# A change to a kernel

A Trainium2 kernel in Tile. Each change is traced through the code before it is run; then its result is given, and at the end why.

## The inputs

From the reference program:

~~~python
D_MODEL = 1024
BATCH = 1
SEQ = 256
DEPTH = 1
M_HEADS = 4
M_HEAD_DIM = 128
M_WIDTH = M_HEADS * M_HEAD_DIM
M_CHUNK = 128
CONV_WIDTH = 4
N_HEADS = 8
N_KV_GROUPS = 2
N_REP = N_HEADS // N_KV_GROUPS
N_HEAD_DIM = 64
N_WIDTH = N_HEADS * N_HEAD_DIM
N_KV_WIDTH = N_KV_GROUPS * N_HEAD_DIM
CMP_BLOCK = 32
CMP_STRIDE = 16
CMP_HIDDEN = 2 * N_HEAD_DIM
SEL_BLOCK = 64
SEL_TOPK = 16
WINDOW = 512
NSA_Q_BLOCK = 64
REL_BUCKETS = 32
REL_MAX_DIST = 1024
N_BRANCH = 2
BRANCH_WIDTH = 512
D_FF = -(-8 * D_MODEL // (3 * 256)) * 256
RMS_EPS = 1e-6
BIG = 1e9
IN_SIZES = (M_WIDTH, M_WIDTH, M_WIDTH, M_WIDTH, M_HEADS, M_HEADS,
            N_WIDTH, 6 * N_KV_WIDTH, 3 * N_HEADS, N_BRANCH * D_MODEL)
D_IN_TOTAL = sum(IN_SIZES)
MEM_LEN = 256
EPS = 1e-6
GLA_HEADS = 4
GLA_DK = D_MODEL // 8
GLA_DV = D_MODEL // 4
GLA_GATE_RANK = 16
GLA_GATE_TEMP = 16.0
GLA_CHUNK = 64
DSA_HEADS = 8
DSA_KV_HEADS = 2
DSA_HEAD_DIM = 128
IDX_HEADS = 8
IDX_DIM = 64
IDX_TOPK_MAX = 256
Q_BLOCK = 128
def setup_inputs(seed=0):
    out = dict(first_inputs(seed))
    for name, value in second_inputs(seed + 1).items():
        if name != "x":
            out[name + "_2"] = value
    return out
def setup_inputs(seed=0):
    import zlib
    import numpy as np
    out = dict(_drawn_inputs(seed))
    spreads = {}
    factors = {'g_mlstm_head': 5.229,
     'g_mem_2': 8.0,
     'b_gla_a2_2': 3.368,
     'gla_norm_2': 45.553,
     'dsa_q_norm_2': 38.992,
     'dsa_k_norm_2': 35.07,
     'idx_k_norm_2': 19.335,
     'mem_q_norm_2': 8.0,
     'mem_k_norm_2': 8.0,
     'b_r1_2': 64.0,
     'b_r2_2': 48.096,
     'g_ffn_2': 8.0}
    for name, (base, spread) in spreads.items():
        noise = np.random.default_rng([zlib.crc32(name.encode()), seed]).standard_normal(out[name].shape)
        drawn = base * np.exp(spread * noise) if base else spread * noise
        out[name] = jnp.asarray(drawn.astype(out[name].dtype))
    for name, factor in factors.items():
        out[name] = (out[name] * factor).astype(out[name].dtype)
    return out
~~~

## The kernel

This version passes the check below. Parts that the changes do not touch are left out, as marked.

~~~python
import math
from contextlib import ExitStack
import concourse.bass as bass
import concourse.tile as tile
from concourse import mybir
from concourse._compat import with_exitstack
F32 = mybir.dt.float32
F16 = mybir.dt.float16
I32 = mybir.dt.int32
AF = mybir.ActivationFunctionType
OP = mybir.AluOpType
AX = mybir.AxisListType
PSUM = bass.MemoryType.PSUM
DRAM = bass.MemoryType.DRAM
T = 256
D = 1024
# ... lines 17 to 19 left out
SW = 512.0
SX = 16.0
# ... lines 22 to 26 left out
DX = 1.0 / (SW * SX)
# ... lines 28 to 31 left out
for _name, _k in (('g_mix', 8), ('g_ffn', 8), ('g_final', 8), ('g_mix2', 8), ('g_mem', 8), ('g_ffn2', 8),
                  ('b_nq', 4), ('b_kv', 4), ('b_qk', 8), ('b_mo', 4), ('b_merge', 16), ('conv', 32),
# ... lines 34 to 38 left out
ROWS = {'vsw': (0, 256), 'sm': (256, 32), 'fg': (288, 4), 'r': (292, 20)}
# ... lines 40 to 42 left out
        self.cm, self.bufs = pool, bufs
# ... lines 44 to 48 left out
    def tile(self, shape, dt, name, tag=None, bufs=None):
        kw = {}
        if tag is not None:
            kw["tag"] = tag
        if bufs or tag in self.bufs:
            kw["bufs"] = bufs or self.bufs[tag]
        return self.pool.tile(shape, dt, name=name, **kw)
OUT_SHAPE = (T, D)
@with_exitstack
def trunk_kernel(ctx, tc, ap, off, dump=None):
    nc = tc.nc
    V, S, PE, G = nc.vector, nc.scalar, nc.tensor, nc.gpsimd
    if dump is None:
        dump = lambda name, t: None
    const = ctx.enter_context(tc.tile_pool(name="const", bufs=1))
    wraw = ctx.enter_context(tc.tile_pool(name="wraw", bufs=3))
    wsp = ctx.enter_context(tc.tile_pool(name="wsp", bufs=3))
    act = ctx.enter_context(tc.tile_pool(name="act", bufs=1))
    gpool = ctx.enter_context(tc.tile_pool(name="gpool", bufs=2))
    wk = ctx.enter_context(TagPool(tc.tile_pool(name="wk", bufs=2), {"w1k": 7, "w2k": 4, "wh": 6}))
    sm = ctx.enter_context(tc.tile_pool(name="sm", bufs=2))
    pmm = ctx.enter_context(tc.tile_pool(name="pmm", bufs=2, space=PSUM))
# ... lines 71 to 73 left out
    def mm_ps():
        return pmm.tile([128, 512], F32, name="mm_ps")
    def at_ps():
        return pat.tile([128, 512], F32, name="at_ps")
    def sm_ps():
        return psm.tile([128, 512], F32, name="sm_ps")
    cols = const.tile([128, NCOL], F32, name="cols")
    nc.sync.dma_start(out=cols, in_=ap['cols'])
    memT = act.tile([128, 8, T], F32, name="memT", tag="R2")
    xT = act.tile([128, 8, T], F32, name="xT", tag="R1")
    rows = const.tile([128, NROW], F32, name="rows")
    def col(name, i=0, n=1):
        o = COLS[name][0] + i
        return cols[:, o:o + n]
    def row(name):
        o, n = ROWS[name]
        return rows[:, o:o + n]
    ident = const.tile([128, 128], F32, name="ident")
    ones = const.tile([128, 128], F32, name="ones")
    V.memset(ones, 1.0)
    G.affine_select(out=ident, in_=ones, pattern=[[1, 128]], compare_op=OP.is_equal, fill=0.0, base=0,
                    channel_multiplier=-1)
    cneg = const.tile([128, 128], F32, name="cneg")
    V.memset(cneg, 0.0)
    G.affine_select(out=cneg, in_=cneg, pattern=[[-1, 128]], compare_op=OP.is_ge, fill=NEG, base=0,
                    channel_multiplier=1)
    cpos = const.tile([128, 128], F32, name="cpos")
    V.memset(cpos, 0.0)
    G.affine_select(out=cpos, in_=cpos, pattern=[[1, 128]], compare_op=OP.is_ge, fill=-NEG, base=0,
                    channel_multiplier=-1)
    cbd = const.tile([128, 128], F32, name="cbd")
    G.affine_select(out=cbd, in_=ones, pattern=[[1, 128]], compare_op=OP.is_ge, fill=0.0, base=0,
                    channel_multiplier=-1)
    V.memset(cbd[0:64, 64:128], 0.0)
    rst = const.tile([128, T], F32, name="rst")
# ... lines 109 to 111 left out
    ident16 = const.tile([128, 128], F16, name="ident16")
    V.tensor_copy(ident16, ident)
    ones16 = const.tile([128, 128], F16, name="ones16")
    V.memset(ones16, 1.0)
    triu = const.tile([128, 128], F16, name="triu")
    G.affine_select(out=triu, in_=ones16, pattern=[[1, 128]], compare_op=OP.is_gt, fill=0.0, base=0,
                    channel_multiplier=-1)
    iota1 = const.tile([128, CAP], F32, name="iota1")
    G.iota(iota1, pattern=[[1, CAP]], base=1, channel_multiplier=0, allow_small_or_imprecise_dtypes=True)
    desc4 = const.tile([128, 2, 4], F32, name="desc4")
    G.iota(desc4, pattern=[[0, 2], [-1, 4]], base=4, channel_multiplier=0, allow_small_or_imprecise_dtypes=True)
    bd4 = const.tile([128, 4], F32, name="bd4")
# ... lines 124 to 127 left out
    def load_raw(name, c, slot=None, parts=1):
        o, nb = off[name]
        b0 = 16 * c
        n = min(16, nb - b0)
        if slot is None:
            raw = wraw.tile([128, 2048], F32, name="raw")
        else:
            raw = act.tile([128, 2048], F32, name="raw_" + slot, tag=slot)
        m = n * 128 // parts
        for i in range(parts):
            src = bass.AP(tensor=ws.tensor, offset=ws.offset + (o + b0) * 16384 + i * m,
                          ap=[[n * 128, 128], [1, m]])
            nc.sync.dma_start(out=raw[:, i * m:i * m + m], in_=src)
        return raw, n
    def wchunk(name, c, slot=None, rslot=None, parts=1, after=()):
        raw, n = load_raw(name, c, rslot, parts)
        if slot is None:
            hl = wsp.tile([128, 2, 2048], F16, name="whl")
        else:
            hl = act.tile([128, 2, 2048], F16, name="whl_" + slot, tag=slot)
        hi, lo = hl[:, 0], hl[:, 1]
        m = n * 128 // parts
        with ExitStack() as st:
          for i in after:
            st.enter_context(tc.issue_after(i.ins))
          for i in range(parts):
            p = slice(i * m, i * m + m)
            S.activation(out=hi[:, p], in_=raw[:, p], func=AF.Copy, scale=SW)
            V.scalar_tensor_tensor(lo[:, p], raw[:, p], SW, hi[:, p], op0=OP.mult, op1=OP.subtract)
        return hi, lo, n
    class Blocks:
        def __init__(self, name, c=0):
            self.name, self.c, self.cur, self.i = name, c, None, 0
        def next(self):
            if self.cur is None or self.i == self.cur[2]:
                self.cur = wchunk(self.name, self.c)
                self.c += 1
                self.i = 0
            s = slice(self.i * 128, self.i * 128 + 128)
            self.i += 1
            return self.cur[0][:, s], self.cur[1][:, s]
    def mtile(out, blk, x, k0, nk, first=True, last=True):
        xh, xl = x
        for k in range(nk):
            wh, wl = blk.next()
            PE.matmul(out, wh, xh[:, k0 + k], start=first and k == 0, stop=False)
            PE.matmul(out, wh, xl[:, k0 + k], start=False, stop=False)
            PE.matmul(out, wl, xh[:, k0 + k], start=False, stop=last and k == nk - 1)
    def mtiles(out, blk, xs, nk):
        for i in range(0, nk, 8):
            mtile(out, blk, xs[i // 8], 0, min(8, nk - i), first=i == 0, last=i + 8 >= nk)
    def projB(name, c, x, w=None):
        hi, lo, n = w or wchunk(name, c)
        w = n * 128 // 8
        hv = hi[:, :n * 128].rearrange("p (k c) -> p k c", k=8)
        lv = lo[:, :n * 128].rearrange("p (k c) -> p k c", k=8)
        xh, xl = x
        ps = mm_ps().rearrange("p (a c) -> p a c", a=2)
        for a in range(2):
            ts = slice(a * 128, a * 128 + 128)
            for k in range(8):
                PE.matmul(ps[:, a, :w], xh[:, k, ts], hv[:, k], start=k == 0, stop=False)
                PE.matmul(ps[:, a, :w], xh[:, k, ts], lv[:, k], start=False, stop=False)
                PE.matmul(ps[:, a, :w], xl[:, k, ts], hv[:, k], start=False, stop=k == 7)
        return ps[:, :, :w]
    def small_proj(wh, wl, c0, n, x):
        xh, xl = x
        ps = sm_ps()[:, :2 * n].rearrange("p (a c) -> p a c", a=2)
        for a in range(2):
            ts = slice(a * 128, a * 128 + 128)
            for k in range(8):
                h, l = wh[:, k, c0:c0 + n], wl[:, k, c0:c0 + n]
                PE.matmul(ps[:, a], xh[:, k, ts], h, start=k == 0, stop=False)
                PE.matmul(ps[:, a], xh[:, k, ts], l, start=False, stop=False)
                PE.matmul(ps[:, a], xl[:, k, ts], h, start=False, stop=k == 7)
        return ps
    def rsqrt(x, n):
        y = sm.tile([128, 16], F32, name="rs_y")[:, :n]
        t = sm.tile([128, 16], F32, name="rs_t")[:, :n]
# ... lines 207 to 212 left out
    def bcast(ps, c, n=128):
        PE.transpose(ps, c.to_broadcast([n, 128]), ident[:n, :n])
    def colsum(ps, parts):
        for i, p in enumerate(parts):
            PE.matmul(ps, p, ones[:p.shape[0], 0:1], start=i == 0, stop=i == len(parts) - 1)
    def split(src, hi, lo, scale, eng=V):
        S.activation(out=hi, in_=src, func=AF.Copy, scale=scale)
# ... lines 220 to 240 left out
    class Sumsq:
        def __init__(self, eng, tag="kvc"):
            self.eng, self.acc, self.ps, self.tag = eng, None, at_ps()[:, :2], tag
        def add(self, src, m, g=None):
            if self.acc is None:
                sq = self.acc = act.tile([128, 2, T], F32, name="sqa", tag=self.tag)
            else:
                sq = wk.tile([128, 2, T], F32, name="sq", tag="w2k")
            if g is None:
                S.activation(out=sq, in_=src[:, m:m + 2], func=AF.Square)
            else:
                for k in range(2):
                    S.activation(out=sq[:, k], in_=src[:, m + k], func=AF.Square, scale=g[:, m + k:m + k + 1])
            acc = self.acc
            if 0 < m < 6:
                self.eng.tensor_tensor(out=acc, in0=acc, in1=sq, op=OP.add)
            if m == 4:
                self.eng.tensor_tensor(out=acc[:, 0], in0=acc[:, 0], in1=acc[:, 1], op=OP.add)
            if m == 6:
                V.tensor_tensor(sq[:, 0], sq[:, 0], sq[:, 1], op=OP.add)
                V.tensor_tensor(sq[:, 0], sq[:, 0], acc[:, 0], op=OP.add)
                for a in range(2):
                    colsum(self.ps[:, a:a + 1], [sq[:, 0, a * 128:a * 128 + 128]])
        def done(self):
            return self.ps
        def all(self, src):
            for m in range(0, 8, 2):
                self.add(src, m)
            return self.done()
    def mean_rsqrt(ps, n, inv):
        x = sm.tile([128, 16], F32, name="ms")[:, :n]
        V.tensor_scalar(x, ps, inv, EPS, op0=OP.mult, op1=OP.add)
        return rsqrt(x, n)
    def log_sigmoid(z, out, p, n):
        a = wk.tile([128, T], F32, name="ls_a", tag="w1k")[:p, :n]
        S.activation(out=a, in_=z, func=AF.Abs)
        S.activation(out=a, in_=a, func=AF.Exp, scale=-1.0)
        S.activation(out=a, in_=a, func=AF.Ln, bias=1.0)
        V.scalar_tensor_tensor(out, z, 0.0, a, op0=OP.min, op1=OP.subtract)
    gs = const.tile([128, 6, 8], F32, name="gs")
    V.tensor_scalar(gs.rearrange("p g k -> p (g k)"), cols[:, 0:48], SX, None, op0=OP.mult)
    G_MIX, G_FFN, G_FIN, G_MIX2, G_MEM, G_FFN2 = (gs[:, i] for i in range(6))
    V.tensor_tensor(G_MIX2, G_MIX2, col('g_final', 0, 8), op=OP.mult)
    w_first = wchunk('memv', 0, parts=2)
    for i in range(2):
        nc.sync.dma_start(out=memT[:, 4 * i:4 * i + 4], in_=ap['memT'][:, 4 * i:4 * i + 4])
    mh = pair("mh", 8, tag="MH")
    for k in range(8):
        S.activation(out=mh[0][:, k], in_=memT[:, k], func=AF.Copy, scale=G_MEM[:, k:k + 1])
# ... lines 290 to 308 stand in the diff
    split(smw[:, :, :56], smh, sml, SW)
    wrg = const.tile([128, 8, 20], F32, name="wrg")
    for k in range(8):
        V.tensor_scalar(wrg[:, k], smw[:, k, 56:], col('g_ffn2', k), None, op0=OP.mult)
    oh = wk.tile([128, 512], F32, name="oh", tag="w2k")
    tab = sm.tile([128, 8], F32, name="tab", bufs=1)
    V.memset(oh, 0.0)
    V.memset(tab, 0.0)
    nc.sync.dma_start(out=oh[:33, :384], in_=ap['onehot'])
    nc.sync.dma_start(out=tab[:32], in_=ap['rel'])
    V.memset(tab[32:33], NEG)
    pe_ = at_ps()
    PE.matmul(pe_[:8, :384], tab, oh[:, :384], start=True, stop=True)
    e8 = wk.tile([8, 384], F32, name="e8", tag="w2k")
    S.activation(out=e8, in_=pe_[:8, :384], func=AF.Copy, scale=8.0)
    edr = dram.tile([8, 384], F32, name="edr")
    G.dma_start(out=edr, in_=e8)
    bt = act.tile([128, 8, T], F32, name="bt", tag="Q8")
# ... lines 327 to 367 stand in the diff
        k2 = wk.tile([128, 3, 272], F32, name="k2", tag="prt")
        V.memset(k2, 0.0)
        nc.sync.dma_start(out=k2[:, 2, 0:32:2], in_=ap['pe'][j])
        G.dma_start(out=k2[0:64, 0, :T], in_=kvc[0:64, j])
# ... lines 372 to 377 stand in the diff
                      start=k == 0, stop=k == 15)
        z = sm.tile([128, 45], F32, name="cz").rearrange("p (g c) -> p g c", g=3)
        V.tensor_copy(z[:, 2, 0:1], ps[:, 2, 0:1])
        V.tensor_scalar(z[:, 0:2], ps[:, 0:2], z[:, 2, 0:1], None, op0=OP.add)
        th = sm.tile([128, 2, 15], F32, name="cth")
        S.activation(out=th, in_=z[:, 0:2], func=AF.Tanh, scale=0.5)
        if j == 0:
            hd = sm.tile([128, 2, 15], F32, name="chd")
            V.scalar_tensor_tensor(hd, th, 1.0, z[:, 0:2], op0=OP.add, op1=OP.mult)
# ... lines 387 to 393 stand in the diff
            for r_ in range(4):
                V.scalar_tensor_tensor(hr[:, :, r_, :15], th, 1.0, z[:, 0:2], op0=OP.add, op1=OP.mult)
            ps = sm_ps()
            for g in range(2):
                PE.matmul(ps[:, 64 * g:64 * g + 64], hr[:, g].rearrange("p r c -> p (r c)"), wc2[:, 1],
                          start=True, stop=True)
            vc0 = sm.tile([128, 128], F32, name="vc0")
            S.activation(out=vc0, in_=ps[:, :128], func=AF.Copy, scale=0.5)
# ... lines 402 to 420 stand in the diff
        V.tensor_tensor(z, z, mx[:, :, None].to_broadcast([128, 8, nb]), op=OP.subtract)
        S.activation(out=z, in_=z, func=AF.Exp, scale=0.125)
        sx = sm.tile([128, 8], F32, name="csx")
        V.tensor_reduce(out=sx, in_=z, axis=AX.X, op=OP.add)
        V.tensor_scalar(sx, sx, 1e-30, None, op0=OP.max)
        V.reciprocal(out=sx, in_=sx)
        V.tensor_tensor(sx, sx, ngt[:, a, 0:24:3], op=OP.mult)
        pc = wk.tile([128, 8, 32], F32, name="cpc", tag="w1k")
        V.memset(pc, 0.0)
        V.tensor_tensor(pc[:, :, :nb], z, sx[:, :, None].to_broadcast([128, 8, nb]), op=OP.mult)
        pt = sm_ps()
        for g in range(2):
            PE.transpose(pt[:, g * 128:g * 128 + 128], pc[:, 4 * g:4 * g + 4].rearrange("p h c -> p (h c)"), ident)
        V.tensor_copy(pct[:, :, a * 128:a * 128 + 128], pt[:, :T].rearrange("p (g i) -> p g i", g=2))
    y12 = pair("y12", 8, tag="Y")
    yn = (y12[0][:, 0:4], y12[1][:, 0:4])
    for r_ in range(4):
        po = pat.tile([128, 512], F32, name="at_ps")
        for g in range(2):
            h = 4 * g + r_
            gp = slice(64 * g, 64 * g + 64)
            zz = []
            for a in range(2):
                n = 128 * (a + 1)
                ps = at_ps()[:, :2 * n].rearrange("p (b j) -> p b j", b=2)
                PE.matmul(ps, nq[gp, r_, a * 128:a * 128 + 128], ksw[gp, :, :n], start=True, stop=True)
                z = wk.tile([128, 2, T], F32, name="az", tag="w2k")
                nm = sm.tile([128, 2], F32, name="anm")
                sx = sm.tile([128, 2], F32, name="asx")
                for b in range(2):
                    V.tensor_tensor_reduce(out=z[:, b, :n], in0=ps[:, b], in1=bt[:, h, n - 1::-1], scale=-0.125,
                                           scalar=3e38, op0=OP.add, op1=OP.min, accum_out=nm[:, b:b + 1])
                    S.activation(out=z[:, b, :n], in_=z[:, b, :n], func=AF.Exp, scale=-1.0, bias=nm[:, b:b + 1],
                                 accum_out=sx[:, b:b + 1])
                V.reciprocal(out=sx, in_=sx)
                V.tensor_tensor(sx, sx, ngt[:, a, 3 * h + 1:3 * h + 3], op=OP.mult)
                for b in range(2):
                    V.tensor_scalar(z[:, b, :n], z[:, b, :n], sx[:, b:b + 1], None, op0=OP.mult)
                zz.append(z)
# ... lines 460 to 466 left out
            PE.matmul(po[gp, :T], vcb[:, g, r_], pct[:, g], start=True, stop=False)
            for b in range(2):
                vv = vsw[:, :, b * 128 + 64 * g:b * 128 + 64 * g + 64]
                PE.matmul(po[gp, :T], vv[:, 0], prt[:, b, 0:2].rearrange("p c j -> p (c j)"), start=False, stop=False)
                PE.matmul(po[gp, 128:T], vv[:, 1], prt[:, b, 2], start=False, stop=b == 1)
        split(po[:, :T], yn[0][:, r_], yn[1][:, r_], SX)
    dump('yn', yn[0])
    xp = act.tile([128, 8, T + 3], F32, name="xp", tag="K8")
    V.memset(xp[:, :, 0:3], 0.0)
    blk = Blocks('qk')
    for m in range(0, 8, 2):
        ps = mm_ps()
        for j in range(2):
            mtile(ps[:, j * T:j * T + T], blk, u, 0, 8)
        for j in range(2):
            S.activation(out=xp[:, m + j, 3:], in_=ps[:, j * T:j * T + T], func=AF.Identity, scale=DX,
                         bias=col('b_qk', m + j))
# ... lines 484 to 486 left out
    G.dma_start(out=mvrow, in_=bass.AP(tensor=r_ap.tensor, offset=r_ap.offset, ap=[[0, 128], [1, 512]]))
    for c in range(2):
        ps = projB('mv', c, u)
        for a in range(2):
            V.scalar_tensor_tensor(mv[:, a, c * T:c * T + T], ps[:, a], DX, mvrow[:, c * T:c * T + T],
# ... lines 492 to 494 left out
    blk = Blocks('mo')
    bo2 = const.tile([128, 4], F32, name="bo2")
    V.tensor_scalar(bo2, col('b_mo', 0, 4), 0.5, None, op0=OP.mult)
    for m in range(0, 4, 2):
        ps = mm_ps()
        for j in range(2):
            mtile(ps[:, j * T:j * T + T], blk, u, 0, 8)
        for j in range(2):
            S.activation(out=tho[:, m + j], in_=ps[:, j * T:j * T + T], func=AF.Tanh, scale=0.5 * DX,
                         bias=bo2[:, m + j:m + j + 1])
    kap = 0.25 * 128 ** -0.5
    cw = const.tile([128, 4, 8], F32, name="cw")
    V.tensor_copy(cw, col('conv', 0, 32).rearrange("p (j m) -> p j m", j=4))
    V.tensor_scalar(cw[:, :, 4:8], cw[:, :, 4:8], kap, None, op0=OP.mult)
    qk = xp[:, :, 3:]
    for m in range(8):
# ... lines 511 to 515 left out
        S.activation(out=th, in_=cv, func=AF.Tanh, scale=0.5 if m < 4 else 0.5 / kap)
        V.scalar_tensor_tensor(qk[:, m], th, 1.0, cv, op0=OP.add, op1=OP.mult)
    dump('qk', qk)
    gr = act.tile([4, 6, T], F32, name="gr", tag="R2")
    ps = sm_ps()
    for q in range(2):
        for a in range(2):
            PE.transpose(ps[:4, q * T + a * 128:q * T + a * 128 + 128], smx[:, a, 4 * q:4 * q + 4], ident)
# ... lines 524 to 528 left out
    for a in range(2):
        s = slice(a * 128, a * 128 + 128)
        V.tensor_tensor_scan(out=bc[:, s], data0=one4, data1=lf[:, s], initial=0.0, op0=OP.mult, op1=OP.add)
    V.tensor_tensor(gg_, gr[:, 0], bc, op=OP.subtract)
    m1 = sm.tile([4, 2], F32, name="m1")
    V.tensor_tensor_scan(out=mp[:, :128], data0=one4, data1=gg_[:, :128], initial=0.0, op0=OP.mult, op1=OP.max)
    V.tensor_tensor(m1[:, 0:1], bc[:, 127:128], mp[:, 127:128], op=OP.add)
    V.tensor_tensor_scan(out=mp[:, 128:], data0=one4, data1=gg_[:, 128:], initial=m1[:, 0:1], op0=OP.mult, op1=OP.max)
    V.tensor_tensor(em, bc, mp, op=OP.add)
    S.activation(out=em, in_=em, func=AF.Exp, scale=-1.0)
# ... lines 539 to 541 left out
    S.activation(out=wl, in_=gg_[:, :128], func=AF.Exp, bias=m1[:, 1:2])
    S.activation(out=si, in_=mp[:, 128:], func=AF.Exp, scale=-1.0, bias=m1[:, 0:1])
    ps = sm_ps()
# ... lines 545 to 549 left out
    dump('gc', gc)
    pcl = at_ps()
    for h in range(4):
        qh, kh = qk[:, h], qk[:, 4 + h]
        pb = at_ps()
# ... lines 555 to 559 left out
        pk = at_ps()
        PE.transpose(pk[:, :128], kh[:, :128], ident)
        kt = wk.tile([128, 128], F32, name="kt", tag="wh")
        S.copy(out=kt, in_=pk[:, :128])
# ... lines 564 to 568 left out
        S.copy(out=cst[:, :129], in_=pk[:, 128:257])
        ptl = wk.tile([128, 2, 128], F32, name="ptl", tag="w1k")
        pn = at_ps()
        for a in range(2):
            s = slice(a * 128, a * 128 + 128)
# ... lines 574 to 576 left out
            S.activation(out=dm, in_=dm, func=AF.Exp, scale=-1.0, bias=gc[:, a, h:h + 1])
            V.tensor_tensor(ptl[:, a], dm, pn[:, 256 + a * 128:384 + a * 128], op=OP.mult)
        for a in range(2):
            s = slice(a * 128, a * 128 + 128)
# ... lines 581 to 587 left out
        S.copy(out=num[:, h], in_=pn[:, :T])
        nsq = wk.tile([128, T], F32, name="nsq", tag="w1k")
        S.activation(out=nsq, in_=pn[:, :T], func=AF.Square)
        for a in range(2):
            colsum(pcl[:, 8 + 4 * a + h:8 + 4 * a + h + 1], [nsq[:, a * 128:a * 128 + 128]])
    dd = sm.tile([128, 8], F32, name="dd")
    ms = sm.tile([128, 8], F32, name="msd")
    S.activation(out=dd, in_=pcl[:, :8], func=AF.Abs)
    V.tensor_tensor(dd, dd, gc[:, 4:6].rearrange("p a h -> p (a h)"), op=OP.max)
    V.tensor_scalar(dd, dd, 1e18, None, op0=OP.min)
    V.tensor_tensor(dd, dd, dd, op=OP.mult)
    V.tensor_scalar(ms, pcl[:, 8:16], 1.0 / 128, None, op0=OP.mult)
    V.scalar_tensor_tensor(ms, dd, EPS, ms, op0=OP.mult, op1=OP.add)
    rr = rsqrt(ms, 8)
    ym = (y12[0][:, 4:8], y12[1][:, 4:8])
    for h in range(4):
# ... lines 604 to 606 left out
        V.scalar_tensor_tensor(num[:, h], num[:, h], col('g_head', h), pb[:, :T], op0=OP.mult, op1=OP.mult)
        V.scalar_tensor_tensor(num[:, h], tho[:, h], 1.0, num[:, h], op0=OP.add, op1=OP.mult)
        split(num[:, h], ym[0][:, h], ym[1][:, h], 0.5 * SX)
    dump('ym', ym[0])
    def gate_tiles(nm, bias, gi, x):
        gt = gpool.tile([128, 8, T], F32, name="thg")
        blk = Blocks(nm, 4 * gi)
        for m in range(0, 8, 2):
            ps = mm_ps()
            for j in range(2):
                mtile(ps[:, j * T:j * T + T], blk, x, 0, 8)
            for j in range(2):
                i = 8 * gi + m + j
                S.activation(out=gt[:, m + j], in_=ps[:, j * T:j * T + T], func=AF.Tanh, scale=0.5 * DX,
                             bias=bias[:, i:i + 1])
        return gt
    bm2 = const.tile([128, 16], F32, name="bm2")
    V.tensor_scalar(bm2, col('b_merge', 0, 16), 0.5, None, op0=OP.mult)
    class Gated:
# ... lines 626 to 628 left out
        def add(self, gt, nm, y, nk, out=None, scale=None):
            blk = Blocks(nm)
            for m in range(0, 8, 2):
                ps = mm_ps()
                for j in range(2):
                    mtile(ps[:, j * T:j * T + T], blk, y, 0, nk)
# ... lines 635 to 646 left out
    def residual(nm, xs, nk, res, dst, desc, after):
        blk = Blocks(nm)
        for m in range(0, 8, 2):
            ps = mm_ps()
            for j in range(2):
                mtiles(ps[:, j * T:j * T + T], blk, xs, nk)
            V.scalar_tensor_tensor(dst[:, m:m + 2].rearrange("p k t -> p (k t)"), ps, desc,
# ... lines 654 to 660 left out
    ss = Sumsq(G)
    residual('wout', [mix], 8, xT, x1, DX, lambda m: ss.add(x1, m))
    dump('x1', x1)
    f = pair("f", 8, tag="U")
    normed(x1, G_FFN, mean_rsqrt(ss.done(), 2, 1.0 / D), f)
    mk = act.tile([128, 8, T], F32, name="mk", tag="K8")
    mkp = const.tile([128, 8], F32, name="mkp")
    blk_mk = Blocks('memk')
    def memk_half(i):
        pc = sm_ps()
        for m in range(4 * i, 4 * i + 4, 2):
            ps = mm_ps()
            for j in range(2):
                mtile(ps[:, j * T:j * T + T], blk_mk, mh, 0, 8)
            S.activation(out=mk[:, m:m + 2].rearrange("p k t -> p (k t)"), in_=ps, func=AF.Copy, scale=DX)
            sq = wk.tile([128, 2, T], F32, name="sq", tag="w2k")
            S.activation(out=sq.rearrange("p k t -> p (k t)"), in_=ps, func=AF.Square, scale=DX)
# ... lines 678 to 685 left out
    def gu_unit(blk, x, hid, i, scale, extra=None):
        ps = mm_ps()
# ... lines 688 to 690 left out
        S.activation(out=th, in_=ps[:, :T], func=AF.Tanh, scale=0.5 * DX)
# ... lines 692 to 700 left out
    blk = Blocks('gu')
# ... lines 702 to 727 left out
    V.tensor_tensor(rm2, rmem, rmem, op=OP.mult)
# ... lines 729 to 744 left out
    def sq_cols(ps, src_ps, heads, nh, K=128):
        sq = wk.tile([128, 2, T], F32, name="sq", tag="w2k")
        S.activation(out=sq[:K].rearrange("p k t -> p (k t)"), in_=src_ps[:K], func=AF.Square, scale=DX)
# ... lines 748 to 754 left out
    blk = Blocks('iq')
    for m in range(0, 4, 2):
        ps = mm_ps()
        for j in range(2):
            mtile(ps[:, j * T:j * T + T], blk, u2, 0, 8)
        S.activation(out=iq[:, m:m + 2].rearrange("p k t -> p (k t)"), in_=ps, func=AF.Copy, scale=DX)
    ik = act.tile([128, T], F32, name="ik")
    blk = Blocks('ik')
    ps = mm_ps()
    mtile(ps[:, :T], blk, u2, 0, 8)
    S.activation(out=ik, in_=ps[:, :T], func=AF.Copy, scale=DX)
    sq = wk.tile([128, T], F32, name="iks", tag="w1k")
    S.activation(out=sq[:64], in_=ps[:64, :T], func=AF.Square, scale=DX)
# ... lines 768 to 777 left out
    ps = small_proj(smh, sml, 32, 24, u2)
    V.tensor_scalar(sm2, ps, DX, None, op0=OP.mult)
# ... lines 780 to 795 left out
        G.affine_select(out=dg, in_=dg, pattern=[[-1, 128]], compare_op=OP.is_ge, fill=-3e38, base=0,
                        channel_multiplier=1)
# ... lines 798 to 803 left out
        V.tensor_tensor(dg, dg, cneg, op=OP.add)
    blk = Blocks('dk')
    ps = mm_ps()
    for j in range(2):
        mtile(ps[:, j * T:j * T + T], blk, u2, 0, 8)
    S.activation(out=dk.rearrange("p k t -> p (k t)"), in_=ps, func=AF.Copy, scale=DX)
# ... lines 810 to 820 left out
    ps = projB('dv', 0, u2)
    S.activation(out=dv, in_=ps, func=AF.Copy, scale=DX)
    dq = act.tile([128, 8, T], F32, name="dq", tag="Q8")
    blk = Blocks('dq')
    pc = at_ps()
    for m in range(0, 8, 2):
        ps = mm_ps()
        for j in range(2):
            mtile(ps[:, j * T:j * T + T], blk, u2, 0, 8)
        S.activation(out=dq[:, m:m + 2].rearrange("p k t -> p (k t)"), in_=ps, func=AF.Copy, scale=DX)
# ... lines 831 to 869 left out
    blk = Blocks('mq')
    pc = at_ps()
    for m in range(0, 8, 2):
        ps = mm_ps()
        for j in range(2):
            mtile(ps[:, j * T:j * T + T], blk, u2, 0, 8)
        S.activation(out=mq[:, m:m + 2].rearrange("p k t -> p (k t)"), in_=ps, func=AF.Copy, scale=DX)
# ... lines 877 to 912 left out
    ps = sm_ps()
# ... lines 914 to 926 left out
        ps = at_ps()[:, :T]
        PE.matmul(ps, wa2[:, h * 128:h * 128 + 128], alow, start=True, stop=True)
        S.activation(out=ke[:, h], in_=ps, func=AF.Identity, bias=col('b_a2', h))
    S.activation(out=ec, in_=ke, func=AF.Abs)
    S.activation(out=ec, in_=ec, func=AF.Exp, scale=-1.0)
    S.activation(out=ec, in_=ec, func=AF.Ln, bias=1.0)
# ... lines 933 to 936 left out
        V.tensor_tensor_scan(out=cum[:, h], data0=rst, data1=ke[:, h], initial=0.0, op0=OP.mult, op1=OP.add)
    S.activation(out=ec, in_=cum, func=AF.Exp)
    V.tensor_copy(el, ec[:, :, 63::64])
    S.activation(out=cum, in_=cum, func=AF.Exp, scale=-1.0)
    gq, gk = ec, cum
    for nm_, dst, e_, s_ in (('gq', gq, ec, DX * 128 ** -0.5), ('gk', gk, cum, DX)):
        blk = Blocks(nm_)
# ... lines 944 to 954 left out
        ps = projB('gv', c, u2)
        S.activation(out=gv[:, :, c * T:c * T + T], in_=ps, func=AF.Copy, scale=DX)
# ... lines 957 to 967 left out
        ps = at_ps()
# ... lines 969 to 971 left out
        S.copy(out=ket.rearrange("p a d -> p (a d)"), in_=ps[:, :T])
# ... lines 973 to 995 left out
        S.copy(out=og[:, 2 * h:2 * h + 2].rearrange("p k t -> p (k t)"), in_=po)
        ogs = wk.tile([128, 2, T], F32, name="ogs", tag="w2k")
        S.activation(out=ogs.rearrange("p k t -> p (k t)"), in_=po, func=AF.Square)
        G.tensor_tensor(out=ogs[:, 0], in0=ogs[:, 0], in1=ogs[:, 1], op=OP.add)
# ... lines 1000 to 1003 left out
    blk = Blocks('gg')
    for h in range(4):
        ps = mm_ps()
# ... lines 1007 to 1009 left out
        S.activation(out=th, in_=ps, func=AF.Tanh, scale=0.5 * DX)
        V.scalar_tensor_tensor(th, th, 1.0, ps, op0=OP.add, op1=OP.mult)
# ... lines 1012 to 1018 left out
        V.tensor_tensor(oo, oo, th, op=OP.mult)
# ... lines 1020 to 1026 left out
    G.dma_start(out=grow, in_=bass.AP(tensor=g_ap.tensor, offset=g_ap.offset, ap=[[0, 128], [1, D]]))
    x3 = act.tile([128, 8, T], F32, name="x3", tag="K8")
    x3t = act.tile([128, 2, D], F32, name="x3t", tag="R1")
    zt = act.tile([128, 2, D], F32, name="zt", tag="Q8")
    sq3 = act.tile([128, 2, 4], F32, name="sq3")
    lgp = [at_ps() for _ in range(2)]
    def x3_after(m):
# ... lines 1034 to 1040 left out
        cs = slice(m * 128, m * 128 + 256)
# ... lines 1042 to 1044 left out
        S.copy(out=x3t[:, :, cs], in_=pt)
        V.tensor_tensor(zt[:, :, cs], pt, grow[:, None, cs].to_broadcast([128, 2, 256]), op=OP.mult)
    residual('wout2', [mg], 8, x2, x3, DO, x3_after)
    dump('x3', x3)
    r3 = const.tile([128, 4], F32, name="r3")
    ms3 = sm.tile([128, 2, 1], F32, name="ms3", bufs=1)
    V.tensor_reduce(out=ms3, in_=sq3, axis=AX.X, op=OP.add)
    V.tensor_copy(r3[:, 0:2], mean_rsqrt(ms3.rearrange("p a o -> p (a o)"), 2, 1.0 / D))
    V.tensor_scalar(r3[:, 2:4], r3[:, 0:2], SX, None, op0=OP.mult)
    lg = act.tile([128, 2, 20], F32, name="lg")
    for a in range(2):
        V.scalar_tensor_tensor(lg[:, a], lgp[a][:, :20], r3[:, a:a + 1], row('r'), op0=OP.mult, op1=OP.add)
    dump('lg', lg)
    xt = act.tile([128, 2, 2, D], F16, name="xt", tag="U")
    for a in range(2):
        S.activation(out=xt[:, 0, a], in_=zt[:, a], func=AF.Copy, scale=r3[:, 2 + a:3 + a])
    def bc4(c):
        return c.to_broadcast([128, 2, 4])
    def smt(name, n=4, dt=F32):
        return sm.tile([128, 2, n], dt, name=name, bufs=1)
    def first_max(v, tag, dt=F32):
        mx = smt(tag + "m", 1)
        V.tensor_reduce(out=mx, in_=v, axis=AX.X, op=OP.max)
        eq = smt(tag + "e")
        V.tensor_tensor(eq, v, bc4(mx), op=OP.is_equal)
        V.tensor_tensor(eq, eq, desc4, op=OP.mult)
        p = smt(tag + "p", 1)
        V.tensor_reduce(out=p, in_=eq, axis=AX.X, op=OP.max)
        one = smt(tag + "o", 4, dt)
        V.tensor_tensor(one, eq, bc4(p), op=OP.is_equal)
# ... lines 1075 to 1083 left out
    pos = sm.tile([128, 2, 4], F32, name="pos", bufs=1)
    V.scalar_tensor_tensor(pos.rearrange("p a g -> p (a g)"), pr_[:, 0:8], 1.0, gsel.rearrange("p a g -> p (a g)"),
                           op0=OP.add, op1=OP.mult)
    cnt = sm.tile([128, 1], I32, name="cnt", bufs=1)
    V.tensor_reduce(out=cnt, in_=pr_[:, 8:12], axis=AX.X, op=OP.max)
    def one_hots(off):
        g_ = act.tile([128, 2, 4, CAP], F16, name="slot1h")
        for a in range(2):
            p_ = pos[:, a]
            if off:
                p_ = sm.tile([128, 4], F32, name="poff")
# ... lines 1095 to 1102 left out
    V.tensor_tensor(gd, gl, bc4(gmx), op=OP.subtract)
    S.activation(out=gd, in_=gd, func=AF.Exp)
    gw = smt("gw", 1)
    V.tensor_reduce(out=gw, in_=gd, axis=AX.X, op=OP.add)
    V.reciprocal(out=gw, in_=gw)
    es4 = sm.tile([128, 2, 4, 4], F32, name="es4", bufs=1)
# ... lines 1109 to 1119 left out
    V.tensor_tensor(ed, m2_, m1_, op=OP.subtract)
    S.activation(out=ed, in_=ed, func=AF.Exp)
    w0 = smt("w0", 1)
    V.tensor_scalar(w0, ed, 1.0, None, op0=OP.add)
    V.reciprocal(out=w0, in_=w0)
    V.tensor_tensor(w0, w0, gw, op=OP.mult)
    w1_ = smt("w1", 1)
    V.tensor_tensor(w1_, w0, ed, op=OP.mult)
    c4 = smt("c4")
    V.tensor_tensor(c4, o1, bc4(w0), op=OP.mult)
    c4b = smt("c4b")
    V.tensor_tensor(c4b, o2, bc4(w1_), op=OP.mult)
    V.tensor_tensor(c4, c4, c4b, op=OP.add)
    cmb = sm.tile([128, 2, 4, 4], F32, name="cmb", bufs=1)
# ... lines 1134 to 1136 left out
    dump('cmb', cmb)
    ch = sm.tile([128, 2, 16], F16, name="ch", bufs=1)
    cl = sm.tile([128, 2, 16], F16, name="cl", bufs=1)
    cmb_ = cmb.rearrange("p a g e -> p a (g e)")
    first = [S.activation(out=ch, in_=cmb_, func=AF.Copy, scale=SC)]
    first.append(V.scalar_tensor_tensor(cl, cmb_, SC, ch, op0=OP.mult, op1=OP.subtract))
    RAW0 = ('G23', 'G23', 'G23', 'G23')
    RAWS = (None, None, None, 'G23', 'R2', 'Y')
    SLOTS = ('N8', 'MH', 'Y2', 'MV', None, None, None, 'Q8')
    nchunk = [0]
    def xchunk(name, c):
# ... lines 1148 to 1150 left out
        return wchunk(name, c, SLOTS[n % len(SLOTS)], rslot, after=first if n in (6, 7) else ())
    def moe_round(g1h):
# ... lines 1153 to 1155 left out
        def gather(g):
            for s_ in range(2):
                for dh in range(2):
                    ps = at_ps()[:, :4 * CAP]
# ... lines 1160 to 1167 left out
        def weights(g):
            ps = at_ps()
# ... lines 1170 to 1174 left out
            S.activation(out=cb[:, 4 * g:4 * g + 4].rearrange("p e s -> p (e s)"), in_=ps[:, :4 * CAP], func=AF.Copy,
                         scale=0.5 * DX * DX * SH / SC)
# ... lines 1177 to 1179 left out
        def unit(e):
            g = e // 4
            ps = mm_ps()[:, :4 * CAP].rearrange("p (m s) -> p m s", m=4)
            for half, nm in enumerate(('eg', 'eu')):
                hi, lo, _ = xchunk(nm, e)
                for m in range(2):
                    o = ps[:, 2 * half + m]
                    for k in range(8):
                        b = slice((8 * m + k) * 128, (8 * m + k) * 128 + 128)
                        s_ = slice(g * CAP, g * CAP + CAP)
# ... lines 1190 to 1193 left out
        def glu(e, ps):
            th = wk.tile([128, 2, CAP], F32, name="eth", tag="w1k")
            S.activation(out=th, in_=ps[:, 0:2], func=AF.Tanh, scale=0.5 * DX)
            V.scalar_tensor_tensor(th, th, 1.0, ps[:, 0:2], op0=OP.add, op1=OP.mult)
            V.tensor_tensor(th, th, ps[:, 2:4], op=OP.mult)
            G.tensor_tensor(out=th, in0=th, in1=cb[:, e:e + 1].to_broadcast([128, 2, CAP]), op=OP.mult)
            hh = wk.tile([128, 2, 2, CAP], F16, name="ehid", tag="w1k")
            split(th, hh[:, 0], hh[:, 1], 1.0, G)
            hid[e] = hh
        def down(e):
# ... lines 1204 to 1207 left out
            for c in range(2):
                for k in range(2):
                    for i, (x_, w_) in enumerate(((0, hi), (0, lo), (1, hi))):
                        PE.matmul(dps[c], hh[:, x_, k], w_[:, k * D + c * 512:k * D + c * 512 + 512],
# ... lines 1212 to 1223 left out
        ps = unit(0)
        weights(0)
        glu(0, ps)
        for e in range(1, 16):
# ... lines 1228 to 1232 left out
            if e == 3:
                pt = pat.tile([128, 1024], F16, name="at_ps")
# ... lines 1235 to 1238 left out
                out_ps[:] = [[at_ps() for _ in range(2)] for _ in range(2)]
# ... lines 1240 to 1250 left out
def _pack(inp):
    import numpy as np
    g = {k: np.asarray(v) for k, v in inp.items()}
# ... lines 1254 to 1258 left out
    def chunked(b):
        out = []
        for i in range(0, len(b), 16):
            out.append(b[i:i + 16].transpose(1, 0, 2).reshape(-1))
        return np.concatenate(out), len(b)
    def A(w):
        return chunked(blocksA(w))
    def inter(a, b):
# ... lines 1267 to 1269 left out
        return np.stack([A_, B_], axis=1).reshape(-1, 128, 128)
    def Bc(w):
        n = w.shape[1]
        a = w.reshape(8, 128, n // 256, 256).transpose(2, 1, 0, 3)
        return a.reshape(-1), 8 * n // 128
    nqw = w_in[:, 2056:2568].reshape(D, 2, 4, 64).transpose(0, 2, 1, 3).reshape(D, 512)
    kv = w_in[:, 2568:3336].reshape(D, 6, 128)
    b_in = g['b_in'][0]
    bkv = b_in[2568:3336].reshape(6, 128)
    wb = g['w_branch'][0]
    wb1 = wb[1].reshape(2, 4, 64, D).transpose(1, 0, 2, 3).reshape(512, D)
    o2 = {}
    s = 0
    for n_, k_ in (('gq', 512), ('gk', 512), ('gv', 1024), ('gg', 1024), ('ga', 16), ('dq', 1024), ('dk', 256),
                   ('dv', 256), ('iq', 512), ('ik', 64), ('iw', 8), ('mq', 1024), ('gates', 3072)):
        o2[n_] = w2[:, s:s + k_]
        s += k_
# ... lines 1287 to 1293 stand in the diff
        ('gu', chunked(inter(g['w_gate'][0], g['w_up'][0]))), ('down', A(g['w_down'][0])),
        ('memk', A(mkv[:, :D])), ('memv', Bc(mkv[:, D:])), ('iq', A(o2['iq'])),
        ('ik', A(np.concatenate([o2['ik'], o2['ik']], axis=1))), ('dk', A(o2['dk'])), ('dv', Bc(o2['dv'])),
        ('dq', A(o2['dq'])), ('gq', A(o2['gq'])), ('gk', A(o2['gk'])), ('gv', Bc(o2['gv'])), ('gg', A(o2['gg'])),
        ('mq', A(o2['mq'])), ('gates', A(o2['gates'])), ('wod', A(g['w_o_dsa_2'][0])), ('wog', A(g['w_o_gla_2'][0])),
        ('wom', A(g['w_o_mem_2'][0])), ('wout2', A(g['w_out_2'][0])),
        ('eg', chunked(np.concatenate([blocksA(eg[e]) for e in range(16)]))),
        ('eu', chunked(np.concatenate([blocksA(eu[e]) for e in range(16)]))),
        ('ed', (edn.reshape(16, 2, 128, D).transpose(0, 2, 1, 3).reshape(-1), 256)),
    ]
    off, n = {}, 0
    for name, (arr, nb) in items:
        off[name] = (n, nb)
        n += nb
    arrays = {'w': np.concatenate([a for _, (a, _) in items])}
    def colsof(v):
        return v.reshape(-1, 128).T
    gh = lambda v: np.concatenate([v, v])
    parts = {
# ... lines 1313 to 1319 stand in the diff
        'dsa_q': colsof(g['dsa_q_norm_2'][0]), 'dsa_k': colsof(g['dsa_k_norm_2'][0]),
        'mem_q': colsof(g['mem_q_norm_2'][0]), 'mem_k': colsof(g['mem_k_norm_2'][0]),
        'gla_g': colsof(g['gla_norm_2'][0]), 'b_a2': colsof(g['b_gla_a2_2'][0]), 'b_gate': colsof(g['b_gate_2'][0]),
    }
    arrays['cols'] = np.concatenate([parts[k] for k in COLS], axis=1)
    arrays['rows'] = np.concatenate([bkv[3], bkv[5], b_in[2048:2056], b_in[3336:3360],
                                     g['b_fgate'][0], g['b_r1_2'][0], g['b_r2_2'][0]])
    wsm = np.concatenate([w_in[:, 2048:2056], w_in[:, 3336:3360], o2['iw'], o2['ga'], g['w_r1_2'][0],
                          g['w_r2_2'][0]], axis=1)
    arrays['wsm'] = wsm.reshape(8, 128, 76).transpose(1, 0, 2)
    arrays['xT'] = g['x'][0].reshape(T, 8, 128).transpose(2, 1, 0)
    arrays['memT'] = g['mem_2'][0].reshape(T, 8, 128).transpose(2, 1, 0)
    arrays['wc1'] = g['w_cmp1'][0].reshape(2, 16, 128, 128).transpose(0, 2, 1, 3).reshape(2, 128, 2048)
# ... lines 1333 to 1338 left out
    dist = np.arange(384) - 127
    n_ = np.maximum(dist, 0)
    nf = np.maximum(n_, 1).astype(np.float32)
    large = 16 + (np.log(nf / np.float32(16)) / np.float32(math.log(64.0)) * np.float32(16)).astype(np.int32)
    bucket = np.where(n_ < 16, n_, np.minimum(large, 31))
    bucket = np.where(dist < 0, 32, bucket)
    oh = np.zeros((33, 384), np.float32)
    oh[bucket, np.arange(384)] = 1.0
    arrays['onehot'] = oh
    return {k: np.ascontiguousarray(v) for k, v in arrays.items()}, off
def kernel(**inputs):
    import numpy as np
# ... lines 1351 to 1363 left out
    return y.reshape(1, T, D)
~~~

## The check

Each version is built for the chip and then run in the instruction-level simulator with its race detector on. The run must end, and the outputs must be finite and agree with the reference within bounds. A version can fail by a data race, a semaphore race, a deadlock, NaN or inf, wrong values, a read of memory that it has not written, or a refusal by the build. The simulator fills memory that was never written with NaN and refuses most reads of bytes that still belong to an earlier tile. Tile gives a tile its slot at its first write; tiles of one tag take their slots in the order in which the code first writes them, while other ready work may be reordered; a deadlock over slots is found when the kernel is built. The race detector takes semaphore waits and drains, with what follows from them, as order. Queue order serves between TensorE's matmuls and transposes, except in the row-tile case below; on another engine it does not order a compute instruction's write after an earlier compute instruction's read, whatever the distance. It also counts as data races, when nothing orders them, two engines on one PSUM bank and 32-partition quadrant, reads included; two matmuls from different row tiles of one tiling mode into one bank and quadrant; and two Pool instructions in which different Q7 cores both read or both write the same 16 partitions, the cores being counted from each operand's start partition. A wait on an engine's compute instruction covers its earlier compute instructions. Most reads of SBUF or PSUM bytes last written under another tensor's name are refused, padding included.

## Change 1, to the kernel above

~~~diff
--- before.py
+++ after.py
@@ -290,19 +290,21 @@
         V.scalar_tensor_tensor(mh[1][:, k], memT[:, k], G_MEM[:, k:k + 1], mh[0][:, k], op0=OP.mult, op1=OP.subtract)
     memv = act.tile([128, 2, D], F32, name="memv", tag="MV")
     def memv_chunk(c):
-        ps = projB('memv', c, mh, w_first if c == 0 else None)
+        ps = projB('memv', c, mh, w_first if c == 0 else wchunk('memv', c, parts=2))
         S.activation(out=memv[:, :, c * T:c * T + T], in_=ps, func=AF.Copy, scale=DX)
+    memv_chunk(0)
     for i in range(4):
         nc.sync.dma_start(out=xT[:, 2 * i:2 * i + 2], in_=ap['xT'][:, 2 * i:2 * i + 2])
+    memv_chunk(1)
     r = mean_rsqrt(Sumsq(V, "pct").all(xT), 2, 1.0 / D)
     u = pair("u", 8, tag="U")
     normed(xT, G_MIX, r, u)
     dump('u', u[0])
-    for c in range(4):
-        memv_chunk(c)
+    memv_chunk(2)
+    memv_chunk(3)
     r_ap = ap['rows']
     nc.sync.dma_start(out=rows, in_=bass.AP(tensor=r_ap.tensor, offset=r_ap.offset, ap=[[0, 128], [1, NROW]]))
-    smw = wraw.tile([128, 2048], F32, name="raw")[:, :608].rearrange("p (k c) -> p k c", k=8)
+    smw = act.tile([128, 608], F32, name="smw", tag="Y").rearrange("p (k c) -> p k c", k=8)
     nc.sync.dma_start(out=smw, in_=ap['wsm'])
     smh = const.tile([128, 8, 56], F16, name="smh")
     sml = const.tile([128, 8, 56], F16, name="sml")
@@ -327,41 +329,21 @@
     G.dma_start(out=bt, in_=bass.AP(tensor=edr.tensor, offset=edr.offset, ap=[[1, 128], [384, 8], [1, T]]))
     n8 = act.tile([128, 8, T], F32, name="n8", tag="N8")
     nq, ksw, vsw = n8[:, 0:4], n8[:, 4:6], n8[:, 6:8]
-    blk = Blocks('nq')
-    for m in range(0, 4, 2):
-        ps = mm_ps()
-        for j in range(2):
-            mtile(ps[:, j * T:j * T + T], blk, u, 0, 8)
-        for j in range(2):
-            S.activation(out=nq[:, m + j], in_=ps[:, j * T:j * T + T], func=AF.Identity, scale=DX,
-                         bias=col('b_nq', m + j))
     kvc = act.tile([128, 2, T], F32, name="kvc")
     blk = Blocks('kv')
-    for m, dst in ((0, ksw), (2, kvc)):
+    for m, dst in ((0, kvc), (2, ksw)):
         ps = mm_ps()
         for j in range(2):
             mtile(ps[:, j * T:j * T + T], blk, u, 0, 8)
         for j in range(2):
             S.activation(out=dst[:, j], in_=ps[:, j * T:j * T + T], func=AF.Identity, scale=DX,
                          bias=col('b_kv', m + j))
-    ps = projB('vsw', 0, u)
-    for a in range(2):
-        V.scalar_tensor_tensor(vsw[:, a], ps[:, a], DX, row('vsw'), op0=OP.mult, op1=OP.add)
-    smx = act.tile([128, 2, 32], F32, name="smx")
-    ps = small_proj(smh, sml, 0, 32, u)
-    for a in range(2):
-        V.scalar_tensor_tensor(smx[:, a], ps[:, a], DX, row('sm'), op0=OP.mult, op1=OP.add)
-        V.tensor_tensor(smx[:, a, 4:8], smx[:, a, 4:8], row('fg'), op=OP.add)
-    dump('smx', smx)
-    ngt = act.tile([128, 2, 24], F32, name="ngt")
-    S.activation(out=ngt, in_=smx[:, :, 8:32], func=AF.Tanh, scale=0.5)
-    V.tensor_scalar(ngt, ngt, 0.5, 0.5, op0=OP.mult, op1=OP.add)
-    rmem = const.tile([128, 2], F32, name="rmem")
-    V.tensor_copy(rmem, mean_rsqrt(Sumsq(G, "vcb").all(memT), 2, 1.0 / D))
-    kc = act.tile([128, 16], F32, name="kc")
+    kc = act.tile([128, 2, 16], F32, name="kc")
+    V.memset(kc, 0.0)
     vcb = act.tile([128, 2, 4, 64], F32, name="vcb")
     wc2 = const.tile([128, 2, 64], F32, name="wc2")
     nc.sync.dma_start(out=wc2, in_=ap['wcmp2'])
+    cw1, ck2 = [], []
     for j in range(2):
         w1 = gpool.tile([128, 8, T], F32, name="thg").rearrange("p k t -> p (k t)")
         nc.sync.dma_start(out=w1, in_=ap['wc1'][j])
@@ -372,6 +354,10 @@
         G.dma_start(out=k2[0:64, 1, :T], in_=kvc[64:128, j])
         G.dma_start(out=k2[64:128, 0, :T - 1], in_=kvc[0:64, j, 1:])
         G.dma_start(out=k2[64:128, 1, :T - 1], in_=kvc[64:128, j, 1:])
+        cw1.append(w1)
+        ck2.append(k2)
+    def compress(j):
+        w1, k2 = cw1[j], ck2[j]
         ps = sm_ps()[:, :45].rearrange("p (g c) -> p g c", g=3)
         for k in range(16):
             PE.matmul(ps, w1[:, k * 128:k * 128 + 128], k2[:, :, 2 * k:2 * k + 225:16],
@@ -387,7 +373,9 @@
             ps = sm_ps()
             for g in range(2):
                 PE.matmul(ps[64 * g:64 * g + 64, :15], wc2[:, 0], hd[:, g], start=True, stop=True)
-            S.activation(out=kc[:, :15], in_=ps[:, :15], func=AF.Copy, scale=0.5)
+            for g in range(2):
+                gp = slice(64 * g, 64 * g + 64)
+                S.activation(out=kc[gp, g, :15], in_=ps[gp, :15], func=AF.Copy, scale=0.5)
         else:
             hr = wk.tile([128, 2, 4, 32], F32, name="chr", tag="w1k")
             V.memset(hr, 0.0)
@@ -402,19 +390,40 @@
             for g in range(2):
                 for r_ in range(4):
                     V.tensor_scalar(vcb[:, g, r_], vc0[:, 64 * g:64 * g + 64], bd4[:, r_:r_ + 1], None, op0=OP.mult)
-    dump('kc', kc[:, :15])
-    dump('vcb', vcb)
+    blk = Blocks('nq')
+    def nq_pair(m):
+        ps = mm_ps()
+        for j in range(2):
+            mtile(ps[:, j * T:j * T + T], blk, u, 0, 8)
+        for j in range(2):
+            S.activation(out=nq[:, m + j], in_=ps[:, j * T:j * T + T], func=AF.Identity, scale=DX,
+                         bias=col('b_nq', m + j))
+    nq_pair(0)
+    compress(0)
+    nq_pair(2)
+    compress(1)
+    ps = projB('vsw', 0, u)
+    for a in range(2):
+        V.scalar_tensor_tensor(vsw[:, a], ps[:, a], DX, row('vsw'), op0=OP.mult, op1=OP.add)
+    smx = act.tile([128, 2, 32], F32, name="smx")
+    ps = small_proj(smh, sml, 0, 32, u)
+    for a in range(2):
+        V.scalar_tensor_tensor(smx[:, a], ps[:, a], DX, row('sm'), op0=OP.mult, op1=OP.add)
+        V.tensor_tensor(smx[:, a, 4:8], smx[:, a, 4:8], row('fg'), op=OP.add)
+    dump('smx', smx)
+    ngt = act.tile([128, 2, 24], F32, name="ngt")
+    S.activation(out=ngt, in_=smx[:, :, 8:32], func=AF.Tanh, scale=0.5)
+    V.tensor_scalar(ngt, ngt, 0.5, 0.5, op0=OP.mult, op1=OP.add)
+    rmem = const.tile([128, 2], F32, name="rmem")
+    V.tensor_copy(rmem, mean_rsqrt(Sumsq(G, "vcb").all(memT), 2, 1.0 / D))
     pct = act.tile([128, 2, T], F32, name="pct")
     for a in range(2):
         nb = 7 if a == 0 else 15
         z = wk.tile([128, 8, 15], F32, name="cmz", tag="w1k")[:, :, :nb]
-        for g in range(2):
-            ps = at_ps()[:, :64].rearrange("p (h c) -> p h c", h=4)
-            for r_ in range(4):
-                PE.matmul(ps[:, r_, :nb], nq[64 * g:64 * g + 64, r_, a * 128:a * 128 + 128],
-                          kc[64 * g:64 * g + 64, :nb], start=True, stop=True)
-            V.tensor_tensor(z[:, 4 * g:4 * g + 4], ps[:, :, :nb],
-                            bt[:, 4 * g:4 * g + 4, 16 * (nb - 1)::-16], op=OP.add)
+        ps = at_ps()[:, :128].rearrange("p (g h c) -> p g h c", g=2, h=4)
+        for r_ in range(4):
+            PE.matmul(ps[:, :, r_], nq[:, r_, a * 128:a * 128 + 128], kc, start=True, stop=True)
+        V.tensor_tensor(z, ps.rearrange("p g h c -> p (g h) c")[:, :, :nb], bt[:, :, 16 * (nb - 1)::-16], op=OP.add)
         mx = sm.tile([128, 8], F32, name="cmx")
         V.tensor_reduce(out=mx, in_=z, axis=AX.X, op=OP.max)
         V.tensor_scalar(mx, mx, -1e20, None, op0=OP.max)
@@ -1287,7 +1296,7 @@
     mkv = g['w_mem_kv_2'][0]
     eg, eu, edn = g['w_gate_2'][0], g['w_up_2'][0], g['w_down_2'][0]
     items = [
-        ('nq', A(nqw)), ('kv', A(np.concatenate([kv[:, 2], kv[:, 4], kv[:, 0], kv[:, 1]], axis=1))),
+        ('nq', A(nqw)), ('kv', A(np.concatenate([kv[:, 0], kv[:, 1], kv[:, 2], kv[:, 4]], axis=1))),
         ('vsw', Bc(np.concatenate([kv[:, 3], kv[:, 5]], axis=1))),
         ('qk', A(w_in[:, :1024])), ('mv', Bc(w_in[:, 1024:1536])), ('mo', A(w_in[:, 1536:2048])),
         ('merge', A(w_in[:, 3360:])), ('wb1', A(wb1)), ('wb0', A(wb[0])), ('wout', A(g['w_out'][0])),
@@ -1313,7 +1322,7 @@
         'g_mix': colsof(g['g_norm_mix'][0]), 'g_ffn': colsof(g['g_norm_ffn'][0]), 'g_final': colsof(g['g_final']),
         'g_mix2': colsof(g['g_mix_2'][0]), 'g_mem': colsof(g['g_mem_2'][0]), 'g_ffn2': colsof(g['g_ffn_2'][0]),
         'b_nq': colsof(b_in[2056:2568].reshape(2, 4, 64).transpose(1, 0, 2).reshape(-1)),
-        'b_kv': colsof(np.concatenate([bkv[2], bkv[4], bkv[0], bkv[1]])),
+        'b_kv': colsof(np.concatenate([bkv[0], bkv[1], bkv[2], bkv[4]])),
         'b_qk': colsof(b_in[:1024]), 'b_mo': colsof(b_in[1536:2048]), 'b_merge': colsof(b_in[3360:]),
         'conv': np.concatenate([colsof(g['conv_qk'][0][j]) for j in range(4)], axis=1),
         'g_head': colsof(g['g_mlstm_head'][0]), 'idx_k': colsof(gh(g['idx_k_norm_2'][0])),
~~~

### Trace

1. The hunks, in diff order.
 - Memv: `memv_chunk` now loads chunks 1 to 3 with `parts=2`. Chunk 0 runs before the xT loads, chunk 1 before the first `Sumsq`, and chunks 2 and 3 after `normed`. Tags: raw, whl, mm_ps.
 - `smw` moves from wraw to act tag "Y", as [128, 608] F32.
 - The `nq` projection moves after `kv`. The `kv` order becomes kvc, then ksw. The vsw, smx, ngt and rmem code moves after both compressions. `kc` becomes [128, 2, 16] and is zeroed.
 - The compression is split into a load loop (lists `cw1`, `ck2`) and `compress(j)`.
 - The kc evacuation becomes two copies, at partitions 0-63 and 64-127.
 - The scores for the compressed branch use K=128 matmuls into [128, 2, 4, 16] of one at_ps bank.
 - Packing: the kv weights and `b_kv` are reordered.

2. Memv. The name has 8·1024/128 = 64 blocks, so 4 chunks with n = 16. With `parts=2`, m = 1024. Part 0 covers columns 0:1024 and part 1 covers 1024:2048, with row step n·128 = 2048. Both raw halves are written before `hi` and `lo` read them. The memv writes land at c·256 for c = 0..3, so all 1024 columns are still covered. Every chunk reads `mh`, which is complete before chunk 0. Nothing is lost here.

3. `smw`: 608 F32 is 8 × 76, matching `wsm` of [128, 8, 76]. Its readers are `split(smw[:, :, :56], ...)` and the `wrg` loop, both before `y12`, the next printed user of tag "Y". The slot passes from smw to y12 once those reads end. The smw DMA writes every byte that is read, so this hunk closes.

4. kv order. Weights are now kv0, kv1, kv2, kv4; columns 0-1 go to kvc and columns 2-3 to ksw. Before, kv2 and kv4 went first, to ksw. `'b_kv'` has the same permutation and is indexed by `m + j`. Each pair takes 2·8 = 16 blocks, exactly one chunk. The values agree.

5. Load loop. Two w1 tiles live at once under tag thg, and gpool has bufs=2. Two k2 tiles live at once under tag "prt"; TagPool's dict does not name "prt", so the pool's bufs=2 applies. `compress(0)` and `compress(1)` release them before any gate tile or attention prt. Two slots suffice.

6. kc. `V.memset(kc, 0.0)` writes all 32 columns. For j = 0, g = 0, the copy goes from ps[0:64, :15] to kc[0:64, 0, :15]; for g = 1, from ps[64:128, :15] to kc[64:128, 1, :15]. The other half of each g column stays zero. A K=128 product of `nq[:, r_, ...]` with kc gives for g only the sum over its own 64 partitions, the same value as the old K=64 matmul. The moving operand is [128, 32] and the output `ps[:, :, r_]` is [128, 2, 16]. Column 15 is zero and written, so no byte is stale.

7. Four matmuls with start=True share one bank. The Trainium skill's PSUM page says the first flag clears bits, not data, over the bank. Each r_ overwrites its own columns and nothing accumulates, so all 128 columns survive. The VectorE add then reads `[:, :, :nb]` as [128, 8, nb]. For nb = 15, `bt[:, :, 224::-16]` gives 15 elements; for nb = 7, 96 down to 0 gives 7. It has one PSUM input and one SBUF input. Legal.

8. Moved rmem. `Sumsq(G, "vcb").all(memT)` takes its accumulator from `act.tile([128, 2, T], ..., tag=self.tag)`, which is tag "vcb" in act with bufs=1. `vcb = act.tile([128, 2, 4, 64], F32, name="vcb")` has no explicit tag, so its tag is its name, "vcb". Both are 2048 bytes per partition in the same single slot. Before the change, the Sumsq ran first and finished, and then vcb took the slot. What is the order now?
 - First write of vcb: `V.tensor_scalar(vcb[:, g, r_], ...)` in `compress(1)`.
 - First write of sqa: the Square activation at m = 0 in `all(memT)`, later in the code.
 - Last read of vcb: `PE.matmul(po[gp, :T], vcb[:, g, r_], pct[:, g], ...)` at r_ = 3, g = 1, later still.
 So sqa cannot get its slot until the attention loop has read vcb for the last time.

9. Could the scheduler simply delay the rmem chain? rmem's value is first needed at `V.tensor_tensor(rm2, rmem, rmem, ...)`, well after attention, so the question turns on shared tags. `Sumsq.__init__` takes `at_ps()[:, :2]`. Its first write is `colsum(self.ps[:, a:a+1], [sq[:, 0, ...]])` at m = 6, which needs `V.tensor_tensor(sq[:, 0], sq[:, 0], acc[:, 0], ...)`, which needs sqa. Tiles of tag at_ps are first written in code order. The next at_ps tile is the scores `ps = at_ps()[:, :128]` for a = 0, then a = 1, then `po` and the window scores.

10. The cycle: scores ps (at_ps) waits for the Sumsq ps to be first written; that waits for sqa; sqa waits for the vcb slot; the vcb slot waits for the po matmuls; those read `pct[:, g]`, which comes from the scores ps, and write `po`, itself a later at_ps tile. More pat buffers do not help, since the block is on order of first write. Tag w2k adds pressure: the sq tiles of m = 2, 4 and 6 hold 3 of its 4 slots while acc is missing, leaving one for `az`, whose two tiles are collected in `zz`. Whether that alone would stall depends on lines 460 to 466, left out; the at_ps cycle does not need it.

11. Does anything release vcb earlier? Its r_ = 0 read already needs pct, so even the first reader is behind the cycle. `Sumsq(V, "pct")` is still before pct's first write, so that reuse is sound. The default "kvc" Sumsq for x1 comes after `compress` and the k2 loads, so kvc is free by then.

12. Remaining: vsw and smx read `u`, `smh`, `sml` and `rows`, all written earlier. `ngt` is written before its first read in the a loop. Nothing else fails.

13. Weighing: the arithmetic and packing hold. The moved rmem line reverses the order in tag "vcb", with bufs=1, and closes a cycle through tag at_ps on every schedule. The forecast is a slot deadlock, found while the kernel is built, before any value exists.

Verdict before the run: it deadlocks (chance of passing: 4 in 100).

### Result

The version deadlocked.

~~~text
DeadlockException: Deadlock detected!
Tile sqa_909 (needed by I-910, InstActivation from kernel.py::250) is waiting for a slot of tag 'vcb' of pool 'act' (bufs=1); all of that tag's slots are held by vcb_591.
Tile mm_ps_1681 (needed by I-1687, InstMatmult from kernel.py::173) is waiting for a slot of tag 'mm_ps' (without tag= or offset=, a tile's tag is its name) of pool 'pmm' (bufs=2); all of that tag's slots are held by mm_ps_1571, mm_ps_1627.
Tile whl_2164 (needed by I-2165, InstActivation from kernel.py::155) is waiting for a slot of tag 'whl' (without tag= or offset=, a tile's tag is its name) of pool 'wsp' (bufs=3); all of that tag's slots are held by whl_1684, whl_1740, whl_2108.
Tile raw_2330 (needed by I-2331, InstDMACopy from kernel.py::140) is waiting for a slot of tag 'raw' (without tag= or offset=, a tile's tag is its name) of pool 'wraw' (bufs=3); all of that tag's slots are held by raw_2162, raw_2218, raw_2274.
If the tiles on a line above must be live at the same time, raise bufs= for their tag or give some of them another tag.
  line 1369, in kernel: with _tile.TileContext(nc) as tc:
~~~

## Trying a fix

Steps 8 to 10 found it: sqa_909, written at I-910, waits in tag 'vcb' of pool 'act' (bufs=1) behind vcb_591. The mm_ps, whl and raw lines likely follow. The moved rmem sum needs a slot free there; tag "pct" has one until pct is written.

~~~diff
--- before.py
+++ after.py
@@ -416,5 +416,5 @@
     V.tensor_scalar(ngt, ngt, 0.5, 0.5, op0=OP.mult, op1=OP.add)
     rmem = const.tile([128, 2], F32, name="rmem")
-    V.tensor_copy(rmem, mean_rsqrt(Sumsq(G, "vcb").all(memT), 2, 1.0 / D))
+    V.tensor_copy(rmem, mean_rsqrt(Sumsq(G, "pct").all(memT), 2, 1.0 / D))
     pct = act.tile([128, 2, T], F32, name="pct")
     for a in range(2):
~~~

Tag "pct" is now written first by the xT sum, then the memT sum, then pct, all [128, 2, T] F32, so its size does not grow. The memT sum needs neither vcb nor the scores, so its at_ps tile is written and released before them. The new risk is a wait of pct on that sum, which closes no cycle. A fault in left-out lines or one hidden behind the build stop remains possible, but less likely. Chance of passing: 88 in 100.

The patched version passed the check.

The pass confirms that taking the memT sum off tag "vcb" cures the fault for the check; the patched version was not run on a chip. It does not confirm the `at_ps` link. The forecast's "written and released before them" goes too far: code order puts only the first write before the scores. The patch adds an order: the first write of `pct` now waits for the sum's last read of `acc`. Each hunk alone stays unproven.

## Why change 1 failed

The deciding rule is the stated one that tiles of one tag are first written in code order, and that a tile takes its slot at that write. The message does not name `at_ps`, so that link stays likely.

Before the change, the `rmem` line stood above the compression loop. The sum therefore had the slot first, and none of its reads depended on `vcb`, so the slot always came free.

On a chip. The build stops while the instructions are being ordered, so no program exists and nothing reaches a chip.

The trace in hindsight. The forecast of a deadlock was right. Step 8 decided it by finding that `vcb` and `sqa` share one slot and that the move reversed their order; steps 9 and 10 supplied the likely cycle through `at_ps`.

Recounted: both tiles take 2048 bytes per partition; `memv` has 4 chunks; the four score matmuls fill 128 columns; the `bt` slices give 15 and 7 elements.

The w2k remark in step 10 rested on left-out lines and stays undecided. The patched version keeps the memv, kc, `smw`, load-loop and packing changes and also the place of the `rmem` line. Its pass agrees with steps 2 to 7 for this check, together and not hunk by hunk.

To carry over. When a block is moved past another tile's first write, check every tag whose slots the two can compete for, whatever its `bufs`; here it is `Sumsq(G, "vcb")` in a pool with bufs=1. Then follow the holder's last reader back to see whether it depends on a tile, such as the `at_ps` one, that the moved block must write first.
